# A change to a kernel

A Trainium2 kernel in raw Bass. Each change is traced through the code before it is run; then its result is given, and at the end why.

## The inputs

From the reference program:

~~~python
D_MODEL = 1024
BATCH = 1
SEQ = 256
DEPTH = 1
CHUNK = 64
Q_BLOCK = 128
EPS = 1e-6
MLA_HEADS = 8
QK_NOPE = 64
QK_ROPE = 32
QK_HEAD = QK_NOPE + QK_ROPE
V_HEAD = 64
Q_LORA = 256
KV_LORA = 128
ROPE_THETA = 10000.0
LRU_WIDTH = 1024
LRU_BLOCKS = 8
LRU_BW = LRU_WIDTH // LRU_BLOCKS
CONV_WIDTH = 4
LRU_C = 8.0
PEER_HEADS = 8
N_KEYS = 128
N_EXPERTS = N_KEYS * N_KEYS
PEER_DKEY = 256
PEER_HALF = PEER_DKEY // 2
PEER_TOPK = 16
TOKEN_BLOCK = 128
IN_COLS = Q_LORA + KV_LORA + QK_ROPE + 2 * LRU_WIDTH + 2 * D_MODEL
IN_SPLITS = [Q_LORA, Q_LORA + KV_LORA, Q_LORA + KV_LORA + QK_ROPE,
             Q_LORA + KV_LORA + QK_ROPE + LRU_WIDTH,
             Q_LORA + KV_LORA + QK_ROPE + 2 * LRU_WIDTH]
N_HEADS_ATTN = 8
HEAD_DIM = 64
ATTN_WIDTH = N_HEADS_ATTN * HEAD_DIM
MOBA_BLOCK = 256
MOBA_TOPK = 3
Q_CHUNK = 32
ROPE_THETA_2 = 500000.0
ROT_DIM = HEAD_DIM // 4
CONV_WIDTH_2 = 512
CONV_K = 3
N_BRANCH = 2
N_GROUPS = 4
EXPERTS_PER_GROUP = 8
TOPK_IN_GROUP = 2
N_MOD = 6
def setup_inputs(seed=0):
    out = dict(first_inputs(seed))
    for name, value in second_inputs(seed + 1).items():
        if name != "x":
            out[name + "_2"] = value
    return out
def setup_inputs(seed=0):
    import zlib
    import numpy as np
    out = dict(_drawn_inputs(seed))
    spreads = {}
    factors = {'norm1_g': 6.223,
     'q_a_norm_g': 8.0,
     'kv_a_norm_g': 8.0,
     'q_norm_g': 8.0,
     'k_norm_g': 8.0,
     'conv_b': 4.096,
     'b_rg': 8.0,
     'b_ig': 7.972,
     'norm2_g': 15.865,
     'g_norm1_2': 5.715,
     'g_norm2_2': 28.944,
     'g_q_2': 64.0,
     'g_k_2': 64.0,
     'conv_b_2': 64.0,
     'b_rg_2': 64.0,
     'b_re_2': 64.0}
    for name, (base, spread) in spreads.items():
        noise = np.random.default_rng([zlib.crc32(name.encode()), seed]).standard_normal(out[name].shape)
        drawn = base * np.exp(spread * noise) if base else spread * noise
        out[name] = __import__('jax').numpy.asarray(drawn.astype(out[name].dtype))
    for name, factor in factors.items():
        out[name] = (out[name] * factor).astype(out[name].dtype)
    return out
~~~

## The kernel

This version passes the check below. Parts that the changes do not touch are left out, as marked.

~~~python
import math
from contextlib import ExitStack
import numpy as np
import concourse.bass as bass
from concourse import mybir
from concourse.alu_op_type import AluOpType as ALU
F32 = mybir.dt.float32
I32 = mybir.dt.int32
U32 = mybir.dt.uint32
ACT = mybir.ActivationFunctionType
AX = mybir.AxisListType
P = 128
T = 256
TT = T // P
D = 1024
DC = D // P
EPS = 1e-6
BIG = 3.4028234663852886e38
# ... lines 19 to 23 left out
PH = 8
NKEY = 128
TOPK = 16
NEXP = 32
DE = 512
SLOTS = 32
OVER = 16
# ... lines 31 to 36 stand in the diff
             ("conv_w", 32), ("conv_b", 8), ("b_rg", 8), ("b_ig", 8), ("lru_lambda", 8),
             ("c_2", 8), ("b_ada_2", 48), ("g_norm1_2", 8), ("g_norm2_2", 8), ("conv_w_2", 12), ("conv_b_2", 4)]
    at, out = 0, {}
# ... lines 40 to 43 left out
def rows_layout():
    sizes = [("q_norm_g", 96), ("k_norm_g", 96), ("g_q_2", 64), ("g_k_2", 64), ("b_rg_2", 4), ("b_re_2", 32)]
    at, out = 0, {}
# ... lines 47 to 50 left out
def constants():
# ... lines 52 to 74 left out
    at, where = 0, {}
# ... lines 76 to 78 left out
    return where, np.ascontiguousarray(np.concatenate([np.asarray(a, np.float32) for _, a in parts], 1))
# ... lines 80 to 90 left out
def make_plan():
    pl = [("ss1", "D", []), ("ada0", "A", [f"ada{i}" for i in range(4)]), ("adaT0", "D", [])]
# ... lines 93 to 101 left out
    turn = lambda r: [(f"bda{r}", "A", [f"bda{i}" for i in range(4 * r, 4 * r + 4)]), (f"bdaT{r}", "A", [])]
    pl += [(f"mg{i}", "A", [f"in_mg{i // 2}"] if i % 2 else []) for i in range(4)] + turn(0)
    pl += [(f"mg{i}", "A", [f"in_mg{i // 2}"] if i % 2 else []) for i in range(4, 8)] + turn(1)
    pl += attention_plan("a")
    pl += turn(2)
    pl += [(f"ya{i}", "D", ["o_attn"] if i == 3 else []) for i in range(4)]
# ... lines 108 to 117 stand in the diff
    pl += [("zk0", "D", []), ("zk1", "D", ["in2_1"]), ("zv0", "A", []), ("zv1", "A", ["in2_2"])]
    pl += [(f"zx{i}", "A", ["in2_3"] if i else []) for i in range(2)]
    pl += [(f"zb{i}", "A", ["in2_4"] if i else []) for i in range(2)]
# ... lines 121 to 124 left out
    pl += [(f"wb{i}", "D", ["w_pb"] if i == 3 else []) for i in range(4)]
    pl += [(f"xp{i}", "D", [f"w_o_2{i // 2}"] if i % 2 else []) for i in range(4)]
    pl += [("ss4", "D", [])]
# ... lines 128 to 133 stand in the diff
        program(nc, g, out, ctx)
def program(nc, g, out, ctx):
# ... lines 136 to 138 left out
    NCST = max(b for _, b in CST.values())
    def sb(name, shape, dt=F32):
        return ctx.enter_context(nc.sbuf_tensor(name, shape, dt))
# ... lines 142 to 148 stand in the diff
    rowv = sb("row_vectors", [P, NROWV])
    cst = sb("constants_sb", [P, NCST])
    mod = sb("modulation", [P, 2, 48])
# ... lines 152 to 158 left out
    posn = sb("positions_sb", [P, TT], I32)
    trig = sb("trig", [P, 6, 32])
    wroute = sb("w_route", [P, DC, 36])
# ... lines 162 to 169 stand in the diff
        return a.rearrange(pat, **kw) if pat else a
    rows_flat = rows[:, :, :].rearrange("p a b -> p (a b)")
# ... lines 172 to 180 left out
    ident, ones = K("ident"), K("ones")
# ... lines 182 to 193 stand in the diff
        eng.wait_ge(emptied[e], evacs(e, n))
    NORMS = {n: i + 1 for i, n in enumerate(("n1", "lora", "aqk0", "aqk1", "n2", "n3", "bqk0", "bqk1", "n4"))}
    def cols_of(w, a, b):
        return w[:, a:b].rearrange("(c p) n -> p c n", p=P)
    def slab3(c, n):
        return lambda s: s[:, 0:c * n].rearrange("p (c n) -> p c n", n=n)
# ... lines 200 to 202 left out
    SL = []
# ... lines 204 to 212 left out
    mg = [(f"in_mg{i}", [(slab3(8, 512), cols_of(g["w_in"], MGC + 512 * i, MGC + 512 * i + 512))]) for i in range(4)]
    bda = [(f"bda{i}", [(slab3(8, 512), cols_of(g["w_ada_2"], 512 * i, 512 * i + 512))]) for i in range(12)]
    SL += mg[0:2] + bda[0:4] + mg[2:4] + bda[4:12]
    SL += [("o_attn", [(slab3(4, 1024), cols_of(g["w_o_attn"], 0, 1024))])]
    SL += [(f"o_lru{i}", [(slab3(8, 512), cols_of(g["w_o_lru"], 512 * i, 512 * i + 512))]) for i in range(2)]
    SL += [(f"w_out{i}", [(slab3(8, 512), cols_of(g["w_out"], 512 * i, 512 * i + 512))]) for i in range(2)]
    SL += [(f"w_query{i}", [(slab3(8, 512), cols_of(g["w_query"], 512 * i, 512 * i + 512))]) for i in range(4)]
    SL += [("keys", [(slab3(16, 128), g["keysT"])])]
# ... lines 221 to 236 stand in the diff
    act_step = sem("act_step")
# ... lines 238 to 252 left out
    bias_ready, exp_ready = sem("max_ready"), sem("exp_ready")
# ... lines 254 to 268 stand in the diff
    m_pwt, m_w2, m_comb = sem("moe_place_turned"), sem("moe_w2_done"), sem("moe_combined")
# ... lines 270 to 304 left out
    cx = view(0, 4 * (T + 2), "p (c t) -> p c t", c=4)
# ... lines 306 to 322 stand in the diff
    best = view(8928, 16)
    bpos = view(8944, 16).bitcast(U32)
# ... lines 325 to 335 stand in the diff
    idx8 = view(6264, 32, "p (a t n) -> p a t n", a=2, t=TT).bitcast(U32)
# ... lines 337 to 364 left out
    place = view(2560, 256, "p (t n) -> p t n", t=TT)
# ... lines 366 to 373 stand in the diff
    def _(sp):
        sp.dma_start(xT[:, :, :], g["xT"]).then_inc(inputs_in, 16)
        sp.dma_start(cols[:, :], g["columns"]).then_inc(inputs_in, 16)
        sp.dma_start(posn[:, :], g["pos"]).then_inc(inputs_in, 16)
        sp.dma_start(cst[:, :], g["constants"]).then_inc(consts_in, 16)
# ... lines 379 to 388 stand in the diff
            for par in range(2):
                e = sp.value_load(etab[0:1, bass.ds(i * 2 + par, 1)], min_val=0, max_val=NEXP - 1)
                base = MOE0 + 3 * par
                for w in range(3):
                    slot = (base + w) % NSLOT
                    sp.wait_ge(m_w2 if w == 2 else m_w13, (i * 2 + par - 1) * (2 if w == 2 else 1))
                    name = ("w1_2", "w3_2", "w2_2")[w]
                    src = g[name][bass.ds(e, 1)].rearrange("o (c p) n -> p (o c) n", p=P)
                    sp.dma_start(slab3(8, 512)(slabs[:, slot, :]) if w < 2 else slab3(4, 1024)(slabs[:, slot, :]),
                                 src).then_inc(slab_loaded[slot], 16)
        sp.wait_ge(x_ready, 4)
        sp.dma_start(out, outT[:, :, :]).then_inc(stored, 16)
        sp.wait_ge(stored, 16)
    @block.tensor
# ... lines 403 to 416 stand in the diff
            b = begin(name)
            for t in range(2):
                for k in range(nk):
                    last = nc.tensor.matmul(b[:, t * T:(t + 1) * T], w[:, k, f0 + t * P:f0 + (t + 1) * P], rhs[:, k, :],
                                            start=(k == 0), stop=(k == nk - 1))
            done(last)
# ... lines 423 to 430 left out
        def turn4(name, src, ready=None):
            b = begin(name)
            if ready:
                pe.wait_ge(*ready)
            for q in range(4):
                last = nc.tensor.transpose(b[:, q * P:(q + 1) * P], src(q), ident)
            done(last)
# ... lines 438 to 443 left out
        def attention(tag, hd, nth):
            for i in range(8):
                t, grp = divmod(i, 4)
# ... lines 447 to 551 left out
        for i in range(4):
            feature_pair(f"yl{i}", slab3(8, 512)(slab(f"o_lru{i // 2}")), T * (i % 2), gate, DC)
        pe.wait_ge(y_ready, 1)
        for i in range(4):
# ... lines 556 to 598 stand in the diff
            w = slab3(8, 512)(slab(slab_name))
            b = begin(name)
# ... lines 601 to 634 left out
        before = K("before")
# ... lines 636 to 641 left out
        for n in range(len(PLAN) - 8, len(PLAN)):
            wait_emptied(pe, PLAN[n][0])
        for c in range(4):
            nc.tensor.matmul(ps[c][:, :], zero, cst[:, 0:512], start=True, stop=False)
        A, B, Cb, Db = ps[4], ps[5], ps[6], ps[7]
# ... lines 647 to 665 left out
        pe.wait_ge(x4_out, 1)
# ... lines 667 to 673 stand in the diff
                s1, s3, s2 = [(MOE0 + 3 * par + q) % NSLOT for q in range(3)]
                ws = [slab3(8, 512)(slabs[:, s1, :]), slab3(8, 512)(slabs[:, s3, :])]
                pe.wait_ge(xt_out, n1)
                pe.wait_ge(y0_out, n1)
                pe.wait_ge(slab_loaded[s1], i * 16 + slot_base[s1] + 16)
                pe.wait_ge(slab_loaded[s3], i * 16 + slot_base[s3] + 16)
# ... lines 680 to 702 left out
                pe.wait_ge(slab_loaded[s2], i * 16 + slot_base[s2] + 16)
                w2 = slab3(4, 1024)(slabs[:, s2, :])
# ... lines 705 to 717 left out
    def _(act):
        A = nc.scalar.activation
        def take(name):
            act.wait_ge(chunk_ready, INDEX[name] + 1)
            return bank(name)
        def freed(ins):
            ins.then_inc(emptied["A"], 1)
        steps = [0]
        def link(ins):
            steps[0] += 1
            ins.then_inc(act_step, 1)
            act.wait_ge(act_step, steps[0])
# ... lines 730 to 798 left out
        for c in range(DC + 1):
# ... lines 800 to 806 left out
            if c >= 1:
# ... lines 808 to 811 left out
                A(dec[:, d, :], gexp[:, d % 2, 0:T], ACT.Exp, scale=small[:, 7, d:d + 1]).then_inc(decay_ready, 1)
                A(gth[:, d % 2, :], gexp[:, d % 2, 0:T], ACT.Tanh, scale=small[:, 6, d:d + 1]).then_inc(decay_ready, 1)
# ... lines 814 to 822 left out
        act.wait_ge(x_ready, 1)
# ... lines 824 to 849 stand in the diff
        modulated(2)
# ... lines 851 to 855 left out
        for dst, kind in ((zx, "zx"), (zb, "zb")):
# ... lines 857 to 863 left out
        A(sqx[:, :, :], xT[:, :, :], ACT.Square).then_inc(square_ready, 1)
# ... lines 865 to 867 left out
        A(gexp4[:, :, :], logit[:, :, 0:4], ACT.Exp).then_inc(route_exp, 1)
        act.wait_ge(routed_ready, 2)
        A(gate2v[:, :, 1:2], gate2v[:, :, 0:1], ACT.Exp).then_inc(route_exp, 1)
# ... lines 871 to 873 left out
        A(xts[:, 0, :, :, :], ps[7][:, T:2 * T].rearrange("p (c a s) -> p c a s", c=4, a=2), ACT.Copy).then_inc(xt_out, 1)
        act.wait_ge(table_ready, 1)
        npair = act.value_load(npair_sb[0:1, :], min_val=NEXP // 2, max_val=(NEXP + OVER) // 2)
        with act.Fori(0, npair) as i:
            for par in range(2):
                n1 = i * 2 + (par + 1)
                act.wait_ge(m_w13, n1)
                A(hps[:, :], ps[4][:, :], ACT.Copy).then_inc(hp_out, 1)
# ... lines 882 to 888 left out
                A(placeT[:, par, :], ps[7][:, 0:T], ACT.Copy).then_inc(placeT_out, 1)
                act.wait_ge(m_w2, n1 * 2 - 1)
# ... lines 891 to 916 stand in the diff
        steps = [0]
        def link(ins):
            steps[0] += 1
            ins.then_inc(dve_step, 1)
            dve.wait_ge(dve_step, steps[0])
        def take(name):
            dve.wait_ge(chunk_ready, INDEX[name] + 1)
            return bank(name)
        def freed(name, ins):
            ins.then_inc(emptied["D"], 1)
            dve.wait_ge(emptied["D"], evacs("D", INDEX[name]))
# ... lines 928 to 937 left out
        def stream_norm(n, name, norm):
            b = take(name)
            freed(name, V.tensor_scalar(var[:, 0:T], b[:, 0:T], 1.0 / D, EPS, ALU.mult, ALU.add))
            V.nop().then_inc(var_ready, 1)
# ... lines 942 to 979 left out
        def attention(tag, hd, nth, bound):
# ... lines 981 to 986 left out
            for h in range(HEADS):
# ... lines 988 to 994 left out
                V.tensor_scalar(nmax[:, h, :], nmax[:, h, :], -scale, None, ALU.mult).then_inc(bias_ready, 1)
                if h in (4, 7):
                    grp = 0 if h == 4 else 1
# ... lines 998 to 1000 left out
        def heads_out(tag, nth, grp):
            dve.wait_ge(exp_ready, 2 * (HEADS * nth + 4 * grp + 4))
# ... lines 1003 to 1008 left out
        def merged(first, second, nth):
# ... lines 1010 to 1017 left out
            V.nop().then_inc(y_ready, 1)
        def residual(name, b):
            for i in range(4):
                bk = take(f"{name}{i}")
                for q in range(2):
                    c = 2 * i + q
                    ins = V.scalar_tensor_tensor(out=xT[:, c, :], in0=bk[:, q * T:(q + 1) * T], scalar=mod[:, b, 16 + c:17 + c],
                                                 in1=xT[:, c, :], op0=ALU.mult, op1=ALU.add)
# ... lines 1026 to 1033 stand in the diff
        link(V.tensor_scalar(small[:, 10, :], lam, -1.0, None, ALU.mult))
# ... lines 1035 to 1046 left out
        src = ang
        for bits in (8, 11, 24):
            part = float(np.round(rest * 2.0 ** (bits - 3)) / 2.0 ** (bits - 3)) if bits < 24 else float(np.float32(rest))
            if bits == 11:
                part = float(np.round(rest * 2.0 ** 16) / 2.0 ** 16)
            rest -= part
            link(V.scalar_tensor_tensor(out=red, in0=turns, scalar=-part, in1=src, op0=ALU.mult, op1=ALU.add))
            src = red
# ... lines 1055 to 1058 left out
        V.nop().then_inc(trig_arg, 1)
# ... lines 1060 to 1068 left out
        link(V.scalar_tensor_tensor(out=q, in0=q, scalar=1.0, in1=z, op0=ALU.add, op1=ALU.mult))
        link(V.tensor_scalar(small[:, 10, :], small[:, 10, :], 0.0, None, ALU.max))
        link(V.scalar_tensor_tensor(out=q, in0=q, scalar=2.0, in1=small[:, 10, :], op0=ALU.mult, op1=ALU.add))
# ... lines 1072 to 1105 left out
        V.scalar_tensor_tensor(out=ckv, in0=ckv, scalar=C("kv_a_norm_g", 0), in1=rst[:, T:2 * T],
                               op0=ALU.mult, op1=ALU.mult).then_inc(lora_ready, 1)
        for t in range(TT):
# ... lines 1109 to 1113 left out
            V.tensor_copy(qk1[:, t, 8:16, HV:HD1], krope[:, t, :].unsqueeze(1).to_broadcast([P, 8, KRC])).then_inc(qk_in, 1)
# ... lines 1115 to 1122 left out
        for c in range(DC):
            gx = gexp[:, c % 2, :]
            dve.wait_ge(emptied["A"], evacs("A", INDEX[f"lr{c}"]))
            link(V.tensor_scalar(gx, gx, 1.0, None, ALU.add))
            V.reciprocal(gx, gx).then_inc(gate_val, 1)
# ... lines 1128 to 1136 left out
        for c in range(DC):
            ins = V.tensor_tensor_scan(out=xc[:, c, :], data0=dec[:, c, :], data1=xc[:, c, :], initial=0.0,
# ... lines 1139 to 1146 left out
        residual("xo", 0)
# ... lines 1148 to 1158 stand in the diff
                dve.wait_ge(route_step, m * ROUTE + n[0])
                if plain:
                    V.tensor_copy(carrier, zero[:, 0:1])
            def top16(lists):
                for half in range(2):
                    a, z = 8 * half, 8 * half + 8
                    ins = [V.max(out=v[:, a:z], in_=src) for v, x, src in lists][-1]
                    then(ins, plain=True)
                    ins = [V.max_index(out=x[:, a:z], in_max=v[:, a:z], in_values=src) for v, x, src in lists][-1]
                    then(ins, plain=half == 0)
                    if half == 0:
                        ins = [V.match_replace(out=src, in_to_replace=v[:, a:z], in_values=src, imm_value=-BIG)
# ... lines 1171 to 1184 stand in the diff
            for q in range(2):
                ins = V.tensor_tensor(hot[:, q, :, :], bhalff[:, q, :].unsqueeze(2).to_broadcast([P, TOPK, TOPK]),
                                      K("iota32")[:, 0:TOPK].unsqueeze(1).to_broadcast([P, TOPK, TOPK]), ALU.is_equal)
            then(ins)
            for q in range(2):
                ins = V.tensor_tensor(hot[:, q, :, :], hot[:, q, :, :], itopf[:, q, :].unsqueeze(1).to_broadcast([P, TOPK, TOPK]), ALU.mult)
            then(ins)
# ... lines 1192 to 1254 stand in the diff
        for t in range(TT):
            freed(f"zk{t}", V.tensor_copy(qk2[:, t, 8:16, :], take(f"zk{t}")[:, :].rearrange("p (h d) -> p h d", h=8)))
            wait_emptied(dve, f"zq{t}")
            V.nop().then_inc(qk_in, 1)
# ... lines 1259 to 1276 left out
        V.nop().then_inc(x_ready, 1)
# ... lines 1278 to 1305 left out
        link(V.tensor_reduce(out=gate2v[:, :, 2:3], in_=gexp4[:, :, :], axis=AX.X, op=ALU.add))
# ... lines 1307 to 1322 left out
        link(V.tensor_tensor_scan(out=cum, data0=ones[:, 0:32], data1=extra, initial=0.0, op0=ALU.mult, op1=ALU.add))
# ... lines 1324 to 1333 left out
        link(V.tensor_reduce(out=oact, in_=oh[:, :, :], axis=AX.X, op=ALU.add))
        link(V.tensor_tensor(oh2[:, :, :], oh[:, :, :], i32c.unsqueeze(1).to_broadcast([P, OVER, NEXP]), ALU.mult))
        link(V.tensor_reduce(out=etabf[:, 32:48], in_=oh2[:, :, :], axis=AX.X, op=ALU.add))
# ... lines 1337 to 1365 left out
        with dve.Fori(0, npair) as i:
            for par in range(2):
                n1 = i * 2 + (par + 1)
                dve.wait_ge(m_pwt, n1)
                for t in range(TT):
                    ins = V.tensor_scalar(place[:, t, :], slot4, keyb[:, t, bass.ds(i * 2 + par, 1)], wb[:, t, bass.ds(i * 2 + par, 1)],
# ... lines 1372 to 1374 left out
                V.tensor_copy(x4s, ps[5][:, :]).then_inc(x4_out, 1)
# ... lines 1376 to 1380 left out
                V.tensor_copy(y4s[:, par, 512:D], ps[5][:, :]).then_inc(y1_out, 1)
        dve.wait_ge(m_comb, npair * 2 + 2)
        for c in range(DC):
            ins = V.scalar_tensor_tensor(out=outT[:, c, :], in0=ps[c // 2][:, (c % 2) * T:(c % 2 + 1) * T], scalar=mod[:, 1, 40 + c:41 + c],
                                         in1=xT[:, c, :], op0=ALU.mult, op1=ALU.add)
        ins.then_inc(x_ready, 1)
def kernel(**inputs):
# ... lines 1388 to 1401 left out
    arrays = {
# ... lines 1403 to 1407 left out
# ... lines 1408 to 1416 stand in the diff
    out = nc.dram_tensor("out_xT", (P, DC, T), F32, kind="ExternalOutput").ap()
# ... lines 1418 to 1421 left out
~~~

## The check

Each version is built for the chip and then run in the instruction-level simulator with its race detector on. The run must end, and the outputs must be finite and agree with the reference within bounds. A version can fail by a data race, a semaphore race, a deadlock, NaN or inf, wrong values, a read of memory that it has not written, or a refusal by the build. The simulator fills memory that was never written with NaN and refuses most reads of bytes that still belong to an earlier tile. The race detector takes semaphore waits and drains, with what follows from them, as order. Queue order serves between TensorE's matmuls and transposes, except in the row-tile case below; on another engine it does not order a compute instruction's write after an earlier compute instruction's read, whatever the distance. It also counts as data races, when nothing orders them, two engines on one PSUM bank and 32-partition quadrant, reads included; two matmuls from different row tiles of one tiling mode into one bank and quadrant; and two Pool instructions in which different Q7 cores both read or both write the same 16 partitions, the cores being counted from each operand's start partition. A wait on an engine's compute instruction covers its earlier compute instructions. Most reads of SBUF or PSUM bytes last written under another tensor's name are refused, padding included.

## Change 1, to the kernel above

~~~diff
--- before.py
+++ after.py
@@ -31,6 +31,7 @@
 NSLOT = 6
 SLAB = 4096
 NROW = 8
+NPAIR = TT * PH
 KEY_OUT = -1.0e6
 def columns_layout():
     sizes = [("c", 8), ("b_ada", 48), ("norm1_g", 8), ("norm2_g", 8), ("q_a_norm_g", 2), ("kv_a_norm_g", 1),
@@ -108,10 +109,12 @@
     pl += [(f"yl{i}", "D", [f"o_lru{i // 2}"] if i % 2 else []) for i in range(4)]
     pl += [(f"xo{i}", "D", [f"w_out{i // 2}"] if i % 2 else []) for i in range(4)]
     pl += [("ss2", "D", [])]
-    pl += [(f"pq{i}", "A", [f"w_query{i // 2}"] if i % 2 else []) for i in range(8)]
-    pl += [(f"sc{t}{i}", "D" if i % 2 else "A", ["keys"] if (t, i) == (1, 3) else []) for t in range(2) for i in range(4)]
+    pl += [(f"pq{i}", "A", []) for i in range(1)]
     pl += [(f"ht{i}", "A", []) for i in range(4)]
-    pl += [(f"po{t}{i}", "D", []) for t in range(2) for i in range(2)]
+    pl += [("sc0", "A", [])]
+    for h in range(1, PH):
+        pl += [(f"pq{h}", "A", [f"w_query{h // 2}"] if h % 2 else []), (f"sc{h}", "A", ["keys"] if h == PH - 1 else [])]
+    pl += [(f"acc{i}", "D", []) for i in range(4)]
     pl += [("ss3", "D", [])]
     pl += [(f"zq{t}", "A", []) for t in range(2)]
     pl[-1] = (pl[-1][0], "A", ["in2_0"])
@@ -128,6 +131,21 @@
     pl += [("rt0", "D", []), ("rt1", "D", []), ("cnt", "D", []), ("pos", "D", [])]
     pl += [(f"hu{i}", "A", []) for i in range(4)]
     return pl
+def bank_plan(plan):
+    banks, turn = [], 0
+    for name, _, _ in plan:
+        if name[:2] in ("ht", "acc"[:2]) and name[-1] in "0123" and name[:-1] in ("ht", "acc"):
+            banks.append(int(name[-1]))
+        elif name[:2] in ("pq", "sc") and name[2:].isdigit():
+            banks.append(4 + turn % 4)
+            turn += 1
+        else:
+            banks.append(len(banks) % 8)
+    before, last = [], {}
+    for n, b in enumerate(banks):
+        before.append(last.get(b))
+        last[b] = n
+    return banks, before
 def build(nc, g, out):
     ctx = ExitStack()
     with ctx:
@@ -142,7 +160,7 @@
     def sem(name):
         return ctx.enter_context(nc.semaphore(name))
     slabs = sb("weight_slabs", [P, NSLOT, SLAB])
-    rows = sb("gathered_rows", [P, NROW, D])
+    rows = sb("gathered_rows", [P, 4, 2 * D])
     xT = sb("xT", [P, DC, T])
     hT = sb("hT", [P, DC, T])
     cols = sb("columns", [P, NCOL])
@@ -162,8 +180,6 @@
     small = sb("small", [P, 16, 8])
     zero = sb("zero", [P, P])[:, :]
     posf = sb("positions_f32", [P, TT])
-    tick0, tick = sb("tick_zero", [P, 1], I32), sb("tick", [P, 1], I32)
-    idx_stage = sb("index_stage", [P, 2, TOPK], I32)
     work = sb("work", [P, 10324])
     def view(at, n, pat=None, **kw):
         a = work[:, at:at + n]
@@ -182,12 +198,13 @@
     ps = [ctx.enter_context(nc.psum_tensor(f"bank{i}", [P, 512], F32)) for i in range(8)]
     PLAN = make_plan()
     INDEX = {name: n for n, (name, _, _) in enumerate(PLAN)}
+    BANK, BEFORE = bank_plan(PLAN)
     def evacs(engine, last_index):
         return sum(1 for _, e, _ in PLAN[:last_index + 1] if e == engine)
     chunk_ready = sem("chunk_ready")
     emptied = {"A": sem("chunk_emptied_by_scalar"), "D": sem("chunk_emptied_by_vector")}
     def bank(name):
-        return ps[INDEX[name] % 8]
+        return ps[BANK[INDEX[name]]]
     def wait_emptied(eng, name):
         n = INDEX[name]
         e = PLAN[n][1]
@@ -221,16 +238,32 @@
     SL += [(f"in2_{i}", [(slab3(8, 512), cols_of(g["w_in_2"], 512 * i, 512 * i + 512))]) for i in range(10)]
     SL += [("w_pa", [(slab3(4, 1024), cols_of(g["w_pa_2"], 0, 1024))]), ("w_pb", [(slab3(4, 1024), cols_of(g["w_pb_2"], 0, 1024))])]
     SL += [(f"w_o_2{i}", [(slab3(8, 512), cols_of(g["w_o_2"], 512 * i, 512 * i + 512))]) for i in range(2)]
-    MOE0 = len(SL) % NSLOT
+    slot_of, turn = {}, 0
+    for entry in SL:
+        name = entry[0]
+        if name == "w_query0":
+            turn = 0
+        slot_of[name] = (0, 1, 2, 3)[turn % 4] if name.startswith("w_query") or name == "keys" else turn % NSLOT
+        if name == "keys":
+            turn = -1
+        turn += 1
+    MOE0 = turn % NSLOT
     for e in range(2):
         SL += [(f"moe{e}_w1", [(slab3(8, 512), cols_of(g["w1_2"][e], 0, DE))]), (f"moe{e}_w3", [(slab3(8, 512), cols_of(g["w3_2"][e], 0, DE))]),
                (f"moe{e}_w2", [(slab3(4, 1024), cols_of(g["w2_2"][e], 0, D))])]
+    for q in range(6):
+        slot_of[f"moe{q // 3}_{('w1', 'w3', 'w2')[q % 3]}"] = (MOE0 + q) % NSLOT
     SLAB_AT = {name: n for n, (name, _) in enumerate(SL)}
+    SLOT = [slot_of[name] for name, _ in SL]
+    slab_before, last_in = [], {}
+    for n, (name, _) in enumerate(SL):
+        slab_before.append(last_in.get(SLOT[n]))
+        last_in[SLOT[n]] = name
     slab_done = {s: n for n, (_, _, done) in enumerate(PLAN) for s in done}
     loads_of_slot, slab_value = [0] * NSLOT, []
     for n, (_, dmas) in enumerate(SL):
-        loads_of_slot[n % NSLOT] += 16 * len(dmas)
-        slab_value.append(loads_of_slot[n % NSLOT])
+        loads_of_slot[SLOT[n]] += 16 * len(dmas)
+        slab_value.append(loads_of_slot[SLOT[n]])
     slab_loaded = [sem(f"slab{i}_loaded") for i in range(NSLOT)]
     inputs_in, consts_in = sem("inputs_in"), sem("consts_in")
     dve_step = sem("dve_step")
@@ -254,15 +287,13 @@
     y_ready, x_ready = sem("y_ready"), sem("x_ready")
     stored = sem("stored")
     best_ready, best_exp = sem("best_ready"), sem("best_exp")
+    gate_ready, dot_ready, act_value = sem("gate_ready"), sem("dot_ready"), sem("expert_act_value")
+    gathers_begun = sem("gathers_begun")
     index_ready = sem("expert_index_ready")
     row_in = [sem(f"row{k}_gathered") for k in range(NROW)]
     row_free = [sem(f"row{k}_free") for k in range(NROW)]
-    pool_tick, index_staged = sem("pool_tick"), sem("index_staged")
-    sum_inverse, route_step = sem("sum_inverse"), sem("route_step")
-    gelu_ready, weight_ready = sem("gelu_ready"), sem("expert_weight_ready")
+    route_step = sem("route_step")
     diag_ready = sem("diag_ready")
-    acc_step, sum_ready = sem("vector_sum_step"), sem("tensor_sum_ready")
-    peer_out = sem("peer_rows_ready")
     routed_ready, route_exp = sem("routed_ready"), sem("route_exp")
     assign_ready, table_ready = sem("assignment_ready"), sem("block_table_ready")
     m_w13, m_x4, m_fold, m_xt = sem("moe_w13_done"), sem("moe_picked"), sem("moe_hidden_folded"), sem("moe_x_folded")
@@ -306,17 +337,15 @@
     zb = view(4120, 1024, "p (c t) -> p c t", c=4)
     zx = view(2072, 1024, "p (c t) -> p c t", c=4)
     cv = view(3096, 1024, "p (c t) -> p c t", c=4)
-    qT = rows_flat[:, 0:4096].rearrange("p (c t) -> p c t", c=16)
-    sc = view(0, 4096, "p (t n) -> p t n", t=TT)
+    sc = view(0, 4096, "p (h n) -> p h n", h=PH)
+    qT = view(9240, 1024, "p (b n) -> p b n", b=2)
     htok = view(4096, 2048, "p (t n) -> p t n", t=TT)
     sc_flat = view(0, 4096)
     cand = view(6144, 256)
     hot = view(6400, 512, "p (s k j) -> p s k j", s=2, k=TOPK)
     carrier = view(9188, 1)
     stage = view(6912, 256)
-    accv = view(7168, 1024)
-    diag = view(8192, 640, "p (k n) -> p k n", k=5)
-    peer = view(0, 2048, "p (t n) -> p t n", t=TT)
+    diag = view(7168, NROW * P, "p (k n) -> p k n", k=NROW)
     stop_ = view(8832, 32, "p (g k) -> p g k", g=2)
     itop = view(8864, 32, "p (g k) -> p g k", g=2).bitcast(U32)
     itopf = view(8896, 32, "p (g k) -> p g k", g=2)
@@ -325,11 +354,14 @@
     bhalf = view(8960, 32, "p (s n) -> p s n", s=2).bitcast(U32)
     bhalff = view(8992, 32, "p (s n) -> p s n", s=2)
     ihalf = view(9024, 32, "p (s n) -> p s n", s=2)
-    eidx = view(9056, 32, "p (b n) -> p b n", b=2).bitcast(I32)
-    gsoft = view(9088, 32, "p (b n) -> p b n", b=2)
-    gsum = view(9120, 4, "p (b n) -> p b n", b=2)
-    dots = view(9124, 32, "p (b n) -> p b n", b=2)
-    wexp = view(9156, 32, "p (b n) -> p b n", b=2)
+    eidx = view(8192, NPAIR * TOPK, "p (b n) -> p b n", b=NPAIR).bitcast(I32)
+    gsoft = view(8448, NPAIR * TOPK, "p (b n) -> p b n", b=NPAIR)
+    gsum = view(8704, 2 * NPAIR, "p (b n) -> p b n", b=NPAIR)
+    dots = view(9056, 32)
+    gact = view(9088, 32)
+    wexp = view(9120, 32)
+    row_at = [rows[:, k, :] for k in range(4)]
+    row_at += [slabs[:, 4 + k // 2, (k % 2) * 2 * D:(k % 2 + 1) * 2 * D] for k in range(4)]
     logit = view(6144, 72, "p (t n) -> p t n", t=TT)
     gpad = view(6216, 16, "p (t n) -> p t n", t=TT)
     top8 = view(6232, 32, "p (a t n) -> p a t n", a=2, t=TT)
@@ -366,8 +398,6 @@
     placeT = view(2048, 512, "p (b n) -> p b n", b=2)
     y4s = view(0, 2048, "p (b n) -> p b n", b=2)
     outT = hT[:, :, :]
-    V_TENSOR = [0, 1, 3, 4, 6]
-    V_VECTOR = [2, 5, 7]
     ROUTE = 18
     block = ctx.enter_context(nc.Block())
     @block.sync
@@ -379,10 +409,14 @@
         sp.dma_start(rowv[:, :], g["rows"].partition_broadcast(P)).then_inc(consts_in, 16)
         sp.dma_start(wroute[:, :, :], cols_of(g["w_route"], 0, 36)).then_inc(consts_in, 16)
         for n, (name, dmas) in enumerate(SL):
-            if n >= NSLOT and SL[n - NSLOT][0] in slab_done:
-                sp.wait_ge(chunk_ready, slab_done[SL[n - NSLOT][0]] + 1)
+            if slab_before[n] in slab_done:
+                sp.wait_ge(chunk_ready, slab_done[slab_before[n]] + 1)
+            if name == "in2_0":
+                sp.wait_ge(gathers_begun, 1)
+            if name in ("in2_4", "in2_5"):
+                sp.wait_ge(chunk_ready, INDEX["acc3"] + 1)
             for dst, src in dmas:
-                sp.dma_start(dst(slabs[:, n % NSLOT, :]), src).then_inc(slab_loaded[n % NSLOT], 16)
+                sp.dma_start(dst(slabs[:, SLOT[n], :]), src).then_inc(slab_loaded[SLOT[n]], 16)
         sp.wait_ge(table_ready, 1)
         npair = sp.value_load(npair_sb[0:1, :], min_val=NEXP // 2, max_val=(NEXP + OVER) // 2)
         with sp.Fori(1, npair) as i:
@@ -403,14 +437,13 @@
     def _(pe):
         def begin(name):
             n = INDEX[name]
-            if n >= 8:
-                e = PLAN[n - 8][1]
-                pe.wait_ge(emptied[e], evacs(e, n - 8))
-            return ps[n % 8]
+            if BEFORE[n] is not None:
+                wait_emptied(pe, PLAN[BEFORE[n]][0])
+            return ps[BANK[n]]
         def slab(name):
             n = SLAB_AT[name]
-            pe.wait_ge(slab_loaded[n % NSLOT], slab_value[n])
-            return slabs[:, n % NSLOT, :]
+            pe.wait_ge(slab_loaded[SLOT[n]], slab_value[n])
+            return slabs[:, SLOT[n], :]
         def done(ins):
             ins.then_inc(chunk_ready, 1)
         def feature_pair(name, w, f0, rhs, nk, finish=True):
@@ -556,43 +589,50 @@
             feature_pair(f"xo{i}", slab3(8, 512)(slab(f"w_out{i // 2}")), T * (i % 2), yT, DC)
         sum_squares("ss2", sqx, DC, (square_ready, 2))
         pe.wait_ge(h_ready, 16)
-        for i in range(8):
-            feature_pair(f"pq{i}", slab3(8, 512)(slab(f"w_query{i // 2}")), T * (i % 2), hT, DC)
-        keys = slab3(16, P)(slab("keys"))
-        wait_emptied(pe, "pq7")
-        for t in range(TT):
-            for i in range(4):
-                b = begin(f"sc{t}{i}")
-                for j in range(4):
-                    last = nc.tensor.matmul(b[:, j * P:(j + 1) * P], qT[:, 4 * i + j, t * P:(t + 1) * P],
-                                            keys[:, 4 * i + j, :], start=True, stop=True)
-                done(last)
+        def query(h):
+            feature_pair(f"pq{h}", slab3(8, 512)(slab(f"w_query{h // 2}")), T * (h % 2), hT, DC)
+        def key_scores(h):
+            keys = slab3(16, P)(slab("keys"))
+            wait_emptied(pe, f"pq{h}")
+            b = begin(f"sc{h}")
+            for t in range(TT):
+                for p in range(2):
+                    q = 2 * t + p
+                    last = nc.tensor.matmul(b[:, q * P:(q + 1) * P], qT[:, h % 2, p * T + t * P:p * T + (t + 1) * P],
+                                            keys[:, 2 * h + p, :], start=True, stop=True)
+            done(last)
+        query(0)
         for i in range(4):
             t, half = divmod(i, 2)
             turn4(f"ht{i}", lambda q, t=t, half=half: hT[:, 4 * half + q, t * P:(t + 1) * P])
-        for n in range(INDEX["ht3"] - 7, INDEX["ht3"] + 1):
-            wait_emptied(pe, PLAN[n][0])
+        key_scores(0)
+        query(1)
+        key_scores(1)
+        query(2)
+        key_scores(2)
         pe.wait_ge(zero_ready, 1)
-        for t in range(TT):
-            banks = [ps[2 * t], ps[2 * t + 1]]
-            for h in range(2):
-                nc.tensor.matmul(banks[h][:, :], zero, cst[:, 0:512], start=True, stop=False)
-            with pe.Fori(0, PH) as i:
-                m = i + PH * t
-                for grp in range(2):
-                    for j, k in enumerate(V_TENSOR):
-                        pe.wait_ge(diag_ready, (m * 2 + grp) * len(V_TENSOR) + (j + 1))
-                        pe.wait_ge(row_in[k], (m * 4 + (2 + grp)) * 16 + 16)
-                        nc.tensor.matmul(banks[0][:, :], diag[:, j, :], rows[:, k, 0:512], start=False, stop=False)
-                        nc.tensor.matmul(banks[1][:, :], diag[:, j, :], rows[:, k, 512:D], start=False, stop=False)\
-                            .then_inc(row_free[k], 1)
-            for h in range(2):
-                last = nc.tensor.matmul(banks[h][:, :], zero, cst[:, 0:512], start=False, stop=True)
-            last.then_inc(sum_ready, 1)
-        pe.wait_ge(peer_out, TT)
-        for t in range(TT):
-            for i in range(2):
-                turn4(f"po{t}{i}", lambda q, t=t, i=i: peer[:, t, (4 * i + q) * P:(4 * i + q + 1) * P])
+        for i in range(4):
+            wait_emptied(pe, f"ht{i}")
+            nc.tensor.matmul(ps[i][:, :], zero, cst[:, 0:512], start=True, stop=False)
+        def expert_row(t, k, n):
+            pe.wait_ge(diag_ready, n)
+            for c in range(DC):
+                last = nc.tensor.matmul(ps[c // 2][:, (c % 2) * T + t * P:(c % 2) * T + (t + 1) * P],
+                                        row_at[k][:, D + c * P:D + (c + 1) * P], diag[:, k, :], start=False, stop=False)
+            last.then_inc(row_free[k], 1)
+        for m in range(2):
+            for r in range(TOPK):
+                n = m * TOPK + r
+                if n % 4 == 0 and 4 <= n <= 20:
+                    query(2 + n // 4)
+                    key_scores(2 + n // 4)
+                expert_row(m % 2, r % NROW, n + 1)
+        with pe.Fori(1, PH) as i:
+            for t in range(TT):
+                for r in range(TOPK):
+                    expert_row(t, r % NROW, i * (TT * TOPK) + (t * TOPK + r + 1))
+        for i in range(4):
+            done(nc.tensor.matmul(ps[i][:, :], zero, cst[:, 0:512], start=False, stop=True))
         sum_squares("ss3", sqx, DC, (square_ready, 3))
         pe.wait_ge(h_ready, 24)
         def token_tile(name, slab_name, t):
@@ -667,7 +707,7 @@
         fold_x()
         pe.wait_ge(table_ready, 1)
         npair = pe.value_load(npair_sb[0:1, :], min_val=NEXP // 2, max_val=(NEXP + OVER) // 2)
-        slot_base = [slab_value[[n for n in range(len(SL)) if n % NSLOT == q][-1]] - 16 for q in range(NSLOT)]
+        slot_base = [slab_value[[n for n in range(len(SL)) if SLOT[n] == q][-1]] - 16 for q in range(NSLOT)]
         with pe.Fori(0, npair) as i:
             for par in range(2):
                 n1 = i * 2 + (par + 1)
@@ -824,26 +864,41 @@
         A(sqx[:, :, :], xT[:, :, :], ACT.Square).then_inc(square_ready, 1)
         root(NORMS["n2"], T)
         modulated(1)
-        for i in range(8):
-            freed(A(qT[:, 2 * i:2 * i + 2, :], take(f"pq{i}")[:, :].rearrange("p (c t) -> p c t", c=2), ACT.Copy))
-        for t in range(TT):
-            for i in (0, 2):
-                freed(A(sc[:, t, i * 512:(i + 1) * 512], take(f"sc{t}{i}")[:, :], ACT.Copy))
+        def query_out(h):
+            if h >= 2:
+                act.wait_ge(chunk_ready, INDEX[f"sc{h - 2}"] + 1)
+            freed(A(qT[:, h % 2, :], take(f"pq{h}")[:, :], ACT.Copy))
+        def scores_out(h):
+            freed(A(sc[:, h, :], take(f"sc{h}")[:, :], ACT.Copy))
+        def soft(m):
+            act.wait_ge(best_ready, m + 1)
+            A(gsoft[:, m, :], gsoft[:, m, :], ACT.Exp, accum_out=gsum[:, m, 0:1]).then_inc(best_exp, 1)
+        query_out(0)
         for i in range(4):
             freed(A(htok[:, i // 2, (i % 2) * 512:(i % 2 + 1) * 512], take(f"ht{i}")[:, :], ACT.Copy))
-        for t in range(TT):
-            with act.Fori(0, PH // 2) as i:
-                for par in range(2):
-                    m = i * 2 + (PH * t + par)
-                    act.wait_ge(best_ready, m + 1)
-                    A(gsoft[:, par, :], gsoft[:, par, :], ACT.Exp, accum_out=gsum[:, par, 0:1]).then_inc(best_exp, 1)
-                    act.wait_ge(row_free[NROW - 1], m * 4 + 3)
-                    A(wexp[:, par, :], dots[:, par, :], ACT.Gelu_apprx_tanh).then_inc(gelu_ready, 1)
-                    act.wait_ge(weight_ready, m + 1)
-                    for grp in range(2):
-                        for j, k in enumerate(V_TENSOR):
-                            act.wait_ge(row_free[k], m * 4 + (1 + 3 * grp))
-                            A(diag[:, j, :], ident, ACT.Copy, scale=wexp[:, par, grp * NROW + k:grp * NROW + k + 1]).then_inc(diag_ready, 1)
+        scores_out(0)
+        query_out(1)
+        scores_out(1)
+        query_out(2)
+        scores_out(2)
+        soft(0)
+        soft(1)
+        for m in range(NPAIR):
+            act.wait_ge(gate_ready, m + 1)
+            for r in range(TOPK):
+                n = m * TOPK + r
+                k, col = r % NROW, n % 32
+                if n % 4 == 0 and 4 <= n <= 20:
+                    query_out(2 + n // 4)
+                    scores_out(2 + n // 4)
+                act.wait_ge(dot_ready, n + 1)
+                link(A(gact[:, col:col + 1], dots[:, col:col + 1], ACT.Gelu_apprx_tanh))
+                link(A(wexp[:, col:col + 1], gact[:, col:col + 1], ACT.Copy, scale=gsoft[:, m, r:r + 1]))
+                if n >= NROW:
+                    act.wait_ge(row_free[k], n // NROW)
+                A(diag[:, k, :], ident, ACT.Copy, scale=wexp[:, col:col + 1]).then_inc(diag_ready, 1)
+            if m + 2 < NPAIR:
+                soft(m + 2)
         act.wait_ge(x_ready, 2)
         A(sqx[:, :, :], xT[:, :, :], ACT.Square).then_inc(square_ready, 1)
         root(NORMS["n3"], T)
@@ -891,26 +946,17 @@
                 A(y4s[:, par, 0:512], ps[4][:, :], ACT.Copy).then_inc(y0_out, 1)
     @block.gpsimd
     def _(pool):
-        nc.gpsimd.memset(tick0[:, :], 0).then_inc(pool_tick, 1)
-        pool.wait_ge(pool_tick, 1)
-        for t in range(TT):
-            with pool.Fori(0, PH // 2) as i:
-                for par in range(2):
-                    m = i * 2 + (PH * t + par)
-                    pool.wait_ge(index_ready, m + 1)
-                    nc.gpsimd.tensor_tensor(idx_stage[:, par, :], eidx[:, par, :], tick0[:, :].to_broadcast([P, TOPK]), ALU.add)\
-                        .then_inc(index_staged, 1)
-                    pool.wait_ge(index_staged, m + 1)
-                    for grp in range(4):
-                        for k in range(NROW):
-                            pool.wait_ge(pool_tick, m * 32 + (grp * NROW + k + 1))
-                            pool.wait_ge(row_free[k], m * 4 + (grp + 1))
-                            nc.gpsimd.tensor_tensor(tick[:, :], tick0[:, :], tick0[:, :], ALU.add).then_inc(pool_tick, 1)
-                            n = (grp % 2) * NROW + k
-                            nc.gpsimd.indirect_dma_start(
-                                out=rows[:, k, :], out_offset=None, in_=g["expert_u" if grp < 2 else "expert_v"],
-                                in_offset=bass.IndirectOffsetOnAxis(ap=idx_stage[:, par, n:n + 1], axis=0))\
-                                .then_inc(row_in[k], 16)
+        for m in range(NPAIR):
+            pool.wait_ge(index_ready, m + 1)
+            for r in range(TOPK):
+                n = m * TOPK + r
+                k = r % NROW
+                if n >= NROW:
+                    pool.wait_ge(row_free[k], n // NROW)
+                nc.gpsimd.indirect_dma_start(
+                    out=row_at[k], out_offset=None, in_=g["expert_uv"],
+                    in_offset=bass.IndirectOffsetOnAxis(ap=eidx[:, m, r:r + 1], axis=0)).then_inc(row_in[k], 16)
+        pool.nop().then_inc(gathers_begun, 1)
     @block.vector
     def _(dve):
         V = nc.vector
@@ -1026,8 +1072,6 @@
                 freed(f"{name}{i}", ins)
         V.memset(zero, 0.0).then_inc(zero_ready, 1)
         V.memset(lx[:, :, 0:3], 0.0)
-        for k in range(NROW):
-            V.nop().then_inc(row_free[k], 1)
         dve.wait_ge(inputs_in, 48)
         dve.wait_ge(consts_in, 48)
         lam = C("lru_lambda")
@@ -1148,11 +1192,8 @@
         V.nop().then_inc(x_ready, 1)
         stream_norm(1, "ss2", "n2")
         scaled(1)
-        for t in range(TT):
-            for i in (1, 3):
-                freed(f"sc{t}{i}", V.tensor_copy(sc[:, t, i * 512:(i + 1) * 512], take(f"sc{t}{i}")[:, :]))
-        def route(m, par):
-            n = [0]
+        def route(m, part):
+            n = [0 if part == 0 else 7]
             def then(ins, plain=False):
                 n[0] += 1
                 ins.then_inc(route_step, 1)
@@ -1171,14 +1212,20 @@
                                for v, x, src in lists][-1]
                         then(ins, plain=True)
             at = m * 256
-            then(V.tensor_copy(stage, sc_flat[:, at:at + 256] if isinstance(m, int) else sc_flat[:, bass.ds(at, 256)]), plain=True)
+            if part == 1:
+                second_half(m, then, top16)
+                assert n[0] == ROUTE, n[0]
+                return
+            then(V.tensor_copy(stage, sc_flat[:, at:at + 256]), plain=True)
             top16([(stop_[:, q, :], itop[:, q, :], stage[:, q * NKEY:(q + 1) * NKEY]) for q in range(2)])
             V.tensor_copy(itopf[:, :, :], itop[:, :, :])
             then(V.tensor_tensor(cand.rearrange("p (a b) -> p a b", a=TOPK),
                                  stop_[:, 0, :].unsqueeze(2).to_broadcast([P, TOPK, TOPK]),
                                  stop_[:, 1, :].unsqueeze(1).to_broadcast([P, TOPK, TOPK]), ALU.add), plain=True)
+            assert n[0] == 7, n[0]
+        def second_half(m, then, top16):
             top16([(best, bpos, cand)])
-            V.tensor_tensor(gsoft[:, par, :], best, best[:, 0:1].to_broadcast([P, TOPK]), ALU.subtract).then_inc(best_ready, 1)
+            V.tensor_tensor(gsoft[:, m, :], best, best[:, 0:1].to_broadcast([P, TOPK]), ALU.subtract).then_inc(best_ready, 1)
             V.tensor_single_scalar(bhalf[:, 0, :], bpos, 4, ALU.logical_shift_right)
             then(V.tensor_single_scalar(bhalf[:, 1, :], bpos, 15, ALU.bitwise_and))
             then(V.tensor_copy(bhalff[:, :, :], bhalf[:, :, :]))
@@ -1192,63 +1239,45 @@
             then(V.tensor_reduce(out=ihalf[:, :, :], in_=hot[:, :, :, :], axis=AX.X, op=ALU.add))
             then(V.scalar_tensor_tensor(out=ihalf[:, 0, :], in0=ihalf[:, 0, :], scalar=float(NKEY), in1=ihalf[:, 1, :],
                                         op0=ALU.mult, op1=ALU.add))
-            V.tensor_copy(eidx[:, par, :], ihalf[:, 0, :]).then_inc(index_ready, 1)
-            assert n[0] == ROUTE, n[0]
-        def head(m, par, t, last=False):
-            for grp in range(2):
-                for k in range(NROW):
-                    dve.wait_ge(row_in[k], (m * 4 + grp) * 16 + 16)
-                    n = grp * NROW + k
-                    V.tensor_tensor_reduce(out=rows[:, k, :], in0=rows[:, k, :], in1=htok[:, t, :], scale=1.0, scalar=0.0,
-                                           op0=ALU.mult, op1=ALU.add, accum_out=dots[:, par, n:n + 1]).then_inc(row_free[k], 1)
+            V.tensor_copy(eidx[:, m, :], ihalf[:, 0, :]).then_inc(index_ready, 1)
+        def gates(m):
             dve.wait_ge(best_exp, m + 1)
-            V.reciprocal(gsum[:, par, 1:2], gsum[:, par, 0:1]).then_inc(sum_inverse, 1)
-            dve.wait_ge(sum_inverse, m + 1)
-            dve.wait_ge(gelu_ready, m + 1)
-            V.scalar_tensor_tensor(out=wexp[:, par, :], in0=wexp[:, par, :], scalar=gsum[:, par, 1:2], in1=gsoft[:, par, :],
-                                   op0=ALU.mult, op1=ALU.mult).then_inc(weight_ready, 1)
-            if not last:
-                route(m + 1, 1 - par)
-            dve.wait_ge(weight_ready, m + 1)
-            for grp in range(2):
-                for j, k in enumerate(V_VECTOR):
-                    dve.wait_ge(row_free[V_VECTOR[j - 1]], m * 4 + ((4 if j else 3) + grp if grp or j else 1))
-                    dve.wait_ge(row_in[k], (m * 4 + (2 + grp)) * 16 + 16)
-                    n = grp * NROW + k
-                    V.scalar_tensor_tensor(out=accv, in0=rows[:, k, :], scalar=wexp[:, par, n:n + 1], in1=accv,
-                                           op0=ALU.mult, op1=ALU.add).then_inc(row_free[k], 1)
-        wait_emptied(dve, "sc12")
-        wait_emptied(dve, "sc13")
-        route(0, 0)
+            link(V.reciprocal(gsum[:, m, 1:2], gsum[:, m, 0:1]))
+            V.tensor_scalar(gsoft[:, m, :], gsoft[:, m, :], gsum[:, m, 1:2], None, ALU.mult).then_inc(gate_ready, 1)
+        def row_dot(m, r):
+            n = m * TOPK + r
+            k, col = r % NROW, n % 32
+            dve.wait_ge(row_in[k], (n // NROW + 1) * 16)
+            V.tensor_tensor_reduce(out=row_at[k][:, 0:D], in0=row_at[k][:, 0:D], in1=htok[:, m % 2, :], scale=1.0, scalar=0.0,
+                                   op0=ALU.mult, op1=ALU.add, accum_out=dots[:, col:col + 1]).then_inc(dot_ready, 1)
+        wait_emptied(dve, "sc0")
+        for m in range(2):
+            route(m, 0)
+            route(m, 1)
         a0 = COL["b_ada_2"][0]
         link(V.tensor_tensor(mod[:, 1, :], mod[:, 1, :], cols[:, a0:a0 + 48], ALU.add))
         amuls(2, "g_norm1_2")
         amuls(3, "g_norm2_2")
-        wait_emptied(dve, "ht3")
-        for t in range(TT):
-            V.memset(accv, 0.0).then_inc(acc_step, 1)
-            dve.wait_ge(acc_step, t + 1)
-            pairs = PH // 2 - (1 if t == TT - 1 else 0)
-            with dve.Fori(0, pairs) as i:
-                for par in range(2):
-                    head(i * 2 + (PH * t + par), par, t)
-            if t == TT - 1:
-                head(TT * PH - 2, 0, t)
-                head(TT * PH - 1, 1, t, last=True)
-            dve.wait_ge(row_free[V_VECTOR[-1]], 4 * PH * (t + 1) + 1)
-            dve.wait_ge(sum_ready, t + 1)
-            V.tensor_tensor(peer[:, t, 0:512], ps[2 * t][:, :], accv[:, 0:512], ALU.add)
-            link(V.tensor_tensor(peer[:, t, 512:D], ps[2 * t + 1][:, :], accv[:, 512:D], ALU.add))
-            V.nop().then_inc(peer_out, 1)
-        for t in range(TT):
-            for i in range(2):
-                b = take(f"po{t}{i}")
-                for q in range(4):
-                    c = 4 * i + q
-                    x = xT[:, c, t * P:(t + 1) * P]
-                    ins = V.scalar_tensor_tensor(out=x, in0=b[:, q * P:(q + 1) * P], scalar=mod[:, 0, 40 + c:41 + c], in1=x,
-                                                 op0=ALU.mult, op1=ALU.add)
-                freed(f"po{t}{i}", ins)
+        gates(0)
+        gates(1)
+        for m in range(NPAIR):
+            for r in range(TOPK):
+                if r == 4 and m + 2 < NPAIR:
+                    if m % 2 == 0:
+                        wait_emptied(dve, f"sc{(m + 2) // 2}")
+                    route(m + 2, 0)
+                if r == 12 and m + 2 < NPAIR:
+                    route(m + 2, 1)
+                row_dot(m, r)
+            if 0 < m < NPAIR - 1:
+                gates(m + 1)
+        for i in range(4):
+            b = take(f"acc{i}")
+            for q in range(2):
+                c = 2 * i + q
+                ins = V.scalar_tensor_tensor(out=xT[:, c, :], in0=b[:, q * T:(q + 1) * T], scalar=mod[:, 0, 40 + c:41 + c],
+                                             in1=xT[:, c, :], op0=ALU.mult, op1=ALU.add)
+            freed(f"acc{i}", ins)
         V.nop().then_inc(x_ready, 1)
         stream_norm(2, "ss3", "n3")
         scaled(2)
@@ -1408,9 +1437,10 @@
         "keysT": a["sub_keys"][0].transpose(3, 0, 1, 2).reshape(P, 2 * PH, NKEY),
         "w_route": np.concatenate([a["w_rg_2"][0], a["w_re_2"][0]], axis=1),
     }
-    for name in ("w_ada", "w_in", "w_uq", "w_ukv", "w_o_attn", "w_rg", "w_ig", "w_o_lru", "w_out", "w_query", "expert_u", "expert_v",
+    for name in ("w_ada", "w_in", "w_uq", "w_ukv", "w_o_attn", "w_rg", "w_ig", "w_o_lru", "w_out", "w_query",
                  "w_ada_2", "w_in_2", "w_pa_2", "w_pb_2", "w_o_2", "w1_2", "w3_2", "w2_2"):
         arrays[name] = a[name][0]
+    arrays["expert_uv"] = np.concatenate([a["expert_u"][0], a["expert_v"][0]], axis=1)
     arrays = {k: np.ascontiguousarray(v) for k, v in arrays.items()}
     nc = bacc.Bacc("TRN2", target_bir_lowering=False, num_devices=1)
     g = {k: nc.dram_tensor(f"in_{k}", v.shape, mybir.dt.from_np(v.dtype), kind="ExternalInput").ap() for k, v in arrays.items()}
~~~

### Trace

1. The diff in order.
 - NPAIR = 16.
 - The plan replaces `pq`/`sc`/`ht`/`po` by pq0, ht0-3, sc0, then pq1, sc1 … pq7, sc7, then acc0-3.
 - `bank_plan` puts ht/acc in banks 0-3 and pq/sc in 4-7.
 - `rows` becomes [P,4,2048]; the tick and index staging tensors go.
 - Slabs get an explicit slot map, `slab_before` and new `slab_value`.
 - The semaphores gate_ready, dot_ready, act_value and gathers_begun come in; several others go.
 - The `work` views qT, diag, eidx, gsoft, gsum, dots and wexp move; sc keeps its place with a new split, and gact is new. `row_at` uses rows plus slab slots 4 and 5.
 - SP, PE, ACT, Pool and DVE streams are rewritten for the expert phase.
 - `expert_uv` joins the two tables.

2. Plan length. The removed entries are 8+8+4+4 = 24; the new ones are 1+4+1+14+4 = 24. `len(banks) % 8` therefore gives every later chunk its former bank, and the last eight still cover all eight banks for the MoE phase.

3. Banks. pq0→4, sc0→5, pq1→6, sc1→7, pq2→4, …, pq7→6, sc7→7. `begin` waits for `BEFORE[n]` to be emptied, so pq2 waits for pq0. acc0-3 are opened by zero matmuls after `wait_emptied(pe, f"ht{i}")`, one per bank, and no pq/sc touches banks 0-3. The PSUM side closes.

4. Views in `work`. diag 7168-8192, eidx 8192-8448, gsoft 8448-8704, gsum 8704-8736, stop_ 8832 onwards up to ihalf's end at 9056, dots 9056-9088, gact 9088-9120, wexp 9120-9152, carrier 9188, qT 9240-10264, below 10324. They are disjoint.

5. Slots, run by hand. At `w_query0` the code sets `turn = 0`. `(0, 1, 2, 3)[turn % 4]` gives:
 - w_query0 (turn 0) → slot 0
 - w_query1 → 1
 - w_query2 → 2
 - w_query3 → 3
 - keys (turn 4) → slot 0

 Then `turn = -1`, plus one, gives in2_0 → 0, …, in2_4 → 4, in2_5 → 5. The fourteen slabs from in2_0 to w_o_21 leave MOE0 = 14 % 6 = 2, and moe slots 2,3,4,5,0,1 agree with `(base + w) % NSLOT` at run time.

6. What must happen before keys is loaded? `slab_before[keys]` is the last name in slot 0, `w_query0`. `slab_done["w_query0"]` comes from the plan: `(f"pq{h}", "A", [f"w_query{h // 2}"] if h % 2 else [])`, so h = 1 and the entry is pq1. SP runs `sp.wait_ge(chunk_ready, slab_done[slab_before[n]] + 1)`, that is chunk_ready ≥ INDEX["pq1"] + 1. With pq0 at index s: ht0-3 at s+1…s+4, sc0 at s+5, pq1 at s+6. SP waits for s+7.

7. Who raises chunk_ready to s+7? Only PE's `done` calls, in PE order: `query(0)` (count s+1), four `turn4` (count s+5), then `key_scores(0)`. Its first line is `keys = slab3(16, P)(slab("keys"))`, and `slab` does `pe.wait_ge(slab_loaded[SLOT[n]], slab_value[n])`. That is slab_loaded[0] at the value that includes the keys DMA. `query(1)` is printed after `key_scores(0)`.
 Could another increment satisfy it? slab_loaded[0] is raised by loads into slot 0 only. Before keys the last is w_query0, whose total is 16 below the value wanted. in2_0 comes later in SP's own stream, and the SP Fori loads later still. No other increment reaches it.
 Could chunk_ready stand higher? Each done adds one, and sc0's own is the sixth of this group. It stands at s+5, and SP needs s+7. PE waits for SP and SP waits for PE: a closed cycle, independent of timing.

8. Does the old version show the same shape? There all eight queries precede the key scores, so w_query slabs are finished before keys is read, and keys lay in a sixth-way rotation. The cycle comes from the interleaving together with keys sharing slot 0.

9. The rest of the phase, briefly. Routing steps: part 0 counts 1+5+1 = 7, part 1 counts 5+6 = 11, total 18 = ROUTE, so both asserts hold. Pair m = 2h+t reads sc_flat at 256m = 512h+256t, which matches the bank layout q = 2t+p.

10. Row ring. Gather n = 8 waits row_free[0] ≥ 1, raised by PE's eighth matmul of row 0. Row n = 255 is k = 7 and waits 31. DVE waits row_in (n//8+1)·16, i.e. 16 for n = 0 and 512 for n = 255. PE waits diag_ready n+1, which follows ACT's dot_ready wait and so the gather's landing. Inside the Fori, i = 7, t = 1, r = 15 gives 7·32+32 = 256, the last diag count. The ring is sound.

11. Rewrites of slots 4 and 5: in2_4 and in2_5 wait for acc3's chunk, after all row reads. The diag transposition is right: row[token, feature] as stationary and diag as moving gives feature by token, which acc adds to xT. ACT reaches `soft(m + 2)` after pair m, while DVE routes m+2 within pair m, so no further cycle appears there. dots is reused after 32 rows, but gather n needs row n-8 freed, which follows ACT's read.

12. New operand: the indirect offset now reads `eidx[:, m, r:r + 1]` directly, an int32 view written by DVE before index_ready. The Trainium skill gives indirect DMA to GpSimd, and no stated rule there refuses it.

13. Weighing. The one fault is the cycle of steps 6 and 7, certain on every schedule and met before any expert gather. PE should stop in `key_scores(0)` on slab_loaded[0], SP before the keys DMA on chunk_ready, and ACT and DVE behind them on sc0. The forecast is a hang.

Verdict before the run: it deadlocks (chance of passing: 3 in 100).

### Result

The version deadlocked.

~~~text
DeadlockException: Deadlock detected!
simulate(): machine quiescent with 20 timeline(s) still parked — deadlock:
  core 0 I-1309: parked on SemWait { wait: SyncWait { sync_type: semaphore, id: 103, ant_name: Some("slab0_loaded"), wait_mode: sem_ge_imm, wait_value: Some(160), wait_reg: None }, receive_overhead_ns: 12 }
  core 0 I-143: parked on SemWait { wait: SyncWait { sync_type: semaphore, id: 100, ant_name: Some("chunk_ready"), wait_mode: sem_ge_imm, wait_value: Some(96), wait_reg: None }, receive_overhead_ns: 0 }
  core 0 I-3280: parked on SemWait { wait: SyncWait { sync_type: semaphore, id: 100, ant_name: Some("chunk_ready"), wait_mode: sem_ge_imm, wait_value: Some(95), wait_reg: None }, receive_overhead_ns: 8 }
  core 0 I-5357: parked on SemWait { wait: SyncWait { sync_type: semaphore, id: 147, ant_name: Some("expert_index_ready"), wait_mode: sem_ge_imm, wait_value: Some(1), wait_reg: None }, receive_overhead_ns: 8 }
  core 0 I-6947: parked on SemWait { wait: SyncWait { sync_type: semaphore, id: 101, ant_name: Some("chunk_emptied_by_scalar"), wait_mode: sem_ge_imm, wait_value: Some(53), wait_reg: None }, receive_overhead_ns: 7 }
[cut]
~~~

## Trying a fix

Steps 6 and 7 found it: PE is the wait for `slab0_loaded` at 160, the keys load in slot 0; SP is the wait for `chunk_ready` at 96, pq1 finished. Loading keys before the fourth query slab, into slot 3, and reusing slot 0 for `w_query3` breaks the cycle.

~~~diff
--- before.py
+++ after.py
@@ -234,6 +234,7 @@
     SL += [(f"o_lru{i}", [(slab3(8, 512), cols_of(g["w_o_lru"], 512 * i, 512 * i + 512))]) for i in range(2)]
     SL += [(f"w_out{i}", [(slab3(8, 512), cols_of(g["w_out"], 512 * i, 512 * i + 512))]) for i in range(2)]
-    SL += [(f"w_query{i}", [(slab3(8, 512), cols_of(g["w_query"], 512 * i, 512 * i + 512))]) for i in range(4)]
+    SL += [(f"w_query{i}", [(slab3(8, 512), cols_of(g["w_query"], 512 * i, 512 * i + 512))]) for i in range(3)]
     SL += [("keys", [(slab3(16, 128), g["keysT"])])]
+    SL += [("w_query3", [(slab3(8, 512), cols_of(g["w_query"], 1536, 2048))])]
     SL += [(f"in2_{i}", [(slab3(8, 512), cols_of(g["w_in_2"], 512 * i, 512 * i + 512))]) for i in range(10)]
     SL += [("w_pa", [(slab3(4, 1024), cols_of(g["w_pa_2"], 0, 1024))]), ("w_pb", [(slab3(4, 1024), cols_of(g["w_pb_2"], 0, 1024))])]
@@ -245,5 +246,5 @@
             turn = 0
         slot_of[name] = (0, 1, 2, 3)[turn % 4] if name.startswith("w_query") or name == "keys" else turn % NSLOT
-        if name == "keys":
+        if name == "w_query3":
             turn = -1
         turn += 1
~~~

Keys now waits only for a slab used before the queries. `w_query3` takes turn 4, slot 0, and waits for pq1, which no longer depends on it. The reset after `w_query3` keeps in2_0 at slot 0 and `MOE0` at 2; in2_0 then waits for pq7 and in2_3 for sc7. Recounting the bank, row and gate waits shows no second cycle. The expert phase has not run yet, so a hidden race or a wrong value remains the main risk. Chance of passing: 80 in 100.

The patched version passed the check.

The run confirms that the cycle is gone and that no fault hidden behind it fails the check; the patched version was not run on a chip. The patch cures the fault and keeps the interleaving. `w_query3` gives up loading before pq1 is done, since slot 0 must first be free. Issuing `query(1)` before `key_scores(0)`, with plan and ACT reordered to match, should break the cycle too; that was not run.

## Why change 1 failed

The deciding rule comes from the code: a load may not wait for a chunk that PE issues after a use of that load. Before the change, PE issued all eight queries ahead of the key scores, so every chunk that freed a query slab came before the first read of keys. A chip would hang as well, since the semaphore waits themselves close the cycle; not run.

The trace in hindsight. The trace's forecast was right, and steps 5 to 7 decided it. The doubts taken up in steps 9 to 12 (routing counts, row ring, slots 4 and 5, the direct eidx offset) concern code that the failing run never reached. The patched version keeps those lines as they stand, changes only the order and slots of keys and `w_query3`, and passed in the simulator, so the check found no fault in them. Nothing of it was run on a chip.

To carry over. When work is interleaved and slabs get a new slot map, take each load's wait for its slot's former slab and check that the chunk which releases it is issued before the first use of the new slab, and of any slab that SP loads after it, since SP issues its loads in order.
